# A change to a kernel

A Trainium2 kernel in raw Bass. Each change is traced through the code before it is run; then its result is given, and at the end why.

## The inputs

From the reference program:

~~~python
D_MODEL = 1024
BATCH = 1
SEQ = 256
DEPTH = 2
N_HEADS = 8
N_KV_HEADS = 2
HEAD_DIM = 64
GQA_GROUP = N_HEADS // N_KV_HEADS
ATTN_WIDTH = N_HEADS * HEAD_DIM
KV_WIDTH = N_KV_HEADS * HEAD_DIM
WINDOW = 128
BLOCK = 128
ROPE_THETA = 500000.0
ROT_DIM = HEAD_DIM // 4
POOL_SIZES = (2, 4, 8, 16)
POOL_WIDTH = D_MODEL // 2
POOL_GROUP = POOL_WIDTH // len(POOL_SIZES)
N_BRANCHES = 2
IN_WIDTH = ATTN_WIDTH + 2 * KV_WIDTH + POOL_WIDTH + N_BRANCHES * D_MODEL
D_FF = 2816
EPS = 1e-6
SSD_D_INNER = D_MODEL
SSD_HEADDIM = 64
SSD_HEADS = SSD_D_INNER // SSD_HEADDIM
SSD_GROUPS = 2
SSD_HPG = SSD_HEADS // SSD_GROUPS
SSD_STATE = 128
SSD_CONV = 4
SSD_CHUNK = 128
SSD_CONV_DIM = SSD_D_INNER + 2 * SSD_GROUPS * SSD_STATE
RET_HEADS = 4
RET_QK_DIM = 128
RET_HEAD_V = D_MODEL // RET_HEADS
RET_CHUNK = 128
ROPE_BASE = 10000.0
ATT_Q_HEADS = 16
ATT_KV_HEADS = 2
ATT_GROUP = ATT_Q_HEADS // ATT_KV_HEADS
ATT_HEAD_DIM = D_MODEL // ATT_Q_HEADS
ATT_BLOCK = 128
REL_BUCKETS = 32
def setup_inputs(seed=0):
    out = dict(first_inputs(seed))
    for name, value in second_inputs(seed + 1).items():
        if name != "x":
            out[name + "_2"] = value
    return out
def setup_inputs(seed=0):
    import zlib
    import numpy as np
    out = dict(_drawn_inputs(seed))
    spreads = {}
    factors = {'b_gate': 5.766, 'attn_sink': 8.0, 'attn_sinks_2': 6.973}
    for name, (base, spread) in spreads.items():
        noise = np.random.default_rng([zlib.crc32(name.encode()), seed]).standard_normal(out[name].shape)
        drawn = base * np.exp(spread * noise) if base else spread * noise
        out[name] = __import__('jax').numpy.asarray(drawn.astype(out[name].dtype))
    for name, factor in factors.items():
        out[name] = (out[name] * factor).astype(out[name].dtype)
    return out
~~~

## The kernel

This version passes the check below. Parts that the changes do not touch are left out, as marked.

~~~python
from contextlib import ExitStack
import numpy as np
import concourse.bass as bass
from concourse import mybir
ALU = mybir.AluOpType
ACT = mybir.ActivationFunctionType
AX = mybir.AxisListType
F32 = mybir.dt.float32
F32R = mybir.dt.float32r
ds = bass.ds
P = 128
EPS = 1e-6
# ... lines 13 to 23 left out
                if isinstance(places, int):
                    places = [(k + i) % n for i in range(places)]
                for i, place in enumerate(places):
                    self.total[place] += 1
                    self.at[name, i] = (place, self.total[place])
                k = places[-1] + 1
    def use(self, name, i=0):
        return self.at[name, i]
MIXER_UNITS = (21, 56)
# ... lines 33 to 39 stand in the diff
SPLITS = (
    [("mixp", 2), ("turn_y", 4)],
    [("turn_r", 4), ("turn_s", 4), ("turn_y", 4)],
)
CHUNKS = (
    [("q", (0,)), ("kv", (1,)), ("p", (0,)), ("gate", (1, 0, 1)), ("pv0", (0,)), ("gate_b", (1,)), ("br_p", (1, 1)),
     ("br_a", (0, 1))],
    [("rqk", (0, 1)), ("akv", (0,)), ("aq", (1, 0)), ("rv", (1, 0)), ("rg", (1, 0)), ("gate_r", (1, 0)), ("pv0", (1,)),
     ("br_r", (0, 1)), ("gate_a0", (0,)), ("pv1", (1,)), ("gate_a1", (0,)), ("xbc", (1, 0, 1)), ("br_a", (0, 1)),
# ... lines 49 to 67 left out
    last = {}
# ... lines 69 to 73 left out
        last=last,
        work=Table(4, every(WORK)),
# ... lines 76 to 81 left out
def build(nc, a):
    depth, dm, d_ff = a["ffn1_w1"].shape
    kd = dm // P
    half = dm // 2
# ... lines 86 to 102 left out
    with ExitStack() as ctx:
        def sb(name, shape, dt=F32):
            return ctx.enter_context(nc.sbuf_tensor(name, shape, dt))
        def sem(name):
            return ctx.enter_context(nc.semaphore(name))
# ... lines 108 to 115 left out
        after = nc.alloc_sbuf_tensor_at("after", [P, 16, 2, P], F32, offset=nc.sbuf_base - 2 * kd * 2 * P * 4)
        ident = sb("ident", [P, P])
        field = sb("field", [P, 14400])
# ... lines 119 to 142 left out
        decay = blk[:, 0:1024].rearrange("p (h q) -> p h q", h=4)
        rope2 = blk[:, 1024:1536].rearrange("p (r s n) -> p r s n", r=2, s=2)
        rel_bias = blk[:, 1536:5632].rearrange("p (h k) -> p h k", h=16)
        work = [ctx.enter_context(nc.psum_tensor(f"work{i}", [P, 512], F32)) for i in range(4)]
# ... lines 147 to 153 left out
        A = dict(
            gate=[view(0, 2, dm), view(2048, 2, dm)],
            qk=view(4096, 2, 640), v=view(5888, 2, P),
            p=view(6144, 2, 512),
            qT=view(7168, 8, 2 * P), e=lambda g, r, hp: view(9216 + 512 * (4 * r + hp), 2, 2 * P), pooled=view(13312, 4, 2 * P),
# ... lines 159 to 162 left out
        R = dict(qk=view(2048, 2, dm), v=view(4096, 2, dm), g=view(6144, 2, dm), qT=view(8192, 8, 2 * P),
# ... lines 164 to 172 left out
        B = dict(q=view(11776, 2, dm), oT=view(11776, 4, 2 * P), k=view(13824, 2, P), v=view(14080, 2, P),
                 kk=view(2048, 2, 2, P), kT=view(3072, 2, 2 * P), qT=view(8192, 8, 2 * P), gate=view(9728, 2, dm), e=places)
# ... lines 175 to 197 left out
        work_filled = [sem(f"work_filled{i}") for i in range(4)]
# ... lines 199 to 212 left out
        chunk_read = [sem(f"chunk_read{i}") for i in range(2)]
        exponents_bounded = sem("exponents_bounded")
        dve_step = sem("dve_step")
        rows_ready = sem("rows_ready")
# ... lines 217 to 222 left out
        probs_turned_low = sem("probs_turned_low")
        pv_done = sem("pv_done")
        out_hi = sem("out_hi")
        out_split = sem("out_split")
        gate_ready = sem("gate_ready")
        mixed_ready = sem("mixed_ready")
        table_ready = sem("table_ready")
        scratch_stored = sem("scratch_stored")
# ... lines 231 to 236 stand in the diff
        padded_ready = sem("padded_ready")
        conv_ready = sem("conv_ready")
        xc_ready = sem("xc_ready")
        sums_ready = sem("sums_ready")
        sums_stored = sem("sums_stored")
        sums_loaded = [sem(f"sums_loaded{i}") for i in range(4)]
        after_ready = sem("after_ready")
        decay_ready = sem("decay_ready")
# ... lines 245 to 269 left out
        def count(kind, block, l, name, i=0):
            return T[kind].use((block, l, name), i)
# ... lines 272 to 304 left out
        def chunk_count(block, l, name, i=0, r=1):
            pair, n = count("chunks", block, l, name, i)
            return pair, n * 2 + (r + 1)
        def hidden_slot(step):
            return 0 if step % 2 else 2
        def events(block, l, per, k):
            return l * per[block] + (per[0] * depth if block else 0) + k
        PASSES, ROWS, GATES = (1, 2), (0, 2), (8, 12)
        def key_tiles(block, r):
            return 2 if not block or r else 1
        def gain(name):
            return {"f1": 0, "m": 8, "f2": 16, "s": 24, "ret": 32}[name]
        block_ = ctx.enter_context(nc.Block())
        @block_.sync
        def _(sp):
            def load(pos, parts):
# ... lines 321 to 324 left out
                for dst, src in parts(raw[:, at, :]):
                    sp.dma_start(dst, src).then_inc(raw_loaded[at], 16)
# ... lines 327 to 329 left out
            def gate_up(block, name, l, j, k0):
                wg, wu, off, _ = w_f[block, name]
                def parts(dst):
                    d = dst.rearrange("p (t s n) -> p t s n", t=4, s=2)
# ... lines 334 to 336 left out
            def down(block, name, l, j):
                wd = a[w_f[block, name][3]].rearrange("l (t p) n -> l t p n", p=P)
                def parts(dst):
                    d = dst.rearrange("p (t n) -> p t n", t=2)
                    return tuple((d[:, t, :], wd[l, j * 2 + t, :, :]) for t in range(2))
                return parts
            def small(block, l, name):
# ... lines 344 to 348 left out
                if block:
                    src = {"f1": "ffn1_post_g_2", "f2": "ffn2_post_g_2", "m": "mix_post_g_2"}[name]
                    sp.dma_start(post[:, :], a[src][ds(l, 1), :].partition_broadcast(P)).then_inc(post_loaded, 16)
# ... lines 352 to 357 left out
            def mixer_small(block, l):
                if not block:
                    for dst, src in ((band, "band"), (window, "window")):
                        sp.dma_start(dst, a[src]).then_inc(blk_loaded, 16)
# ... lines 362 to 367 left out
            def ffn(block, name, l, between=lambda j: None):
# ... lines 369 to 371 left out
                else:
                    for t in (0, 2):
                        for dst, src in gate_up(block, name, l, 0, 0)(raw[:, 0, :]):
                            sp.dma_start(dst[:, t:t + 2, :], src[:, t:t + 2, :]) \
# ... lines 376 to 387 left out
            def whole(name, l, k0, c0, cols=512, kts=4):
                def parts(dst):
                    d = dst[:, 0:kts * cols].rearrange("p (t n) -> p t n", t=kts)
# ... lines 391 to 408 left out
            def mixer2(l):
# ... lines 410 to 415 left out
                def branch(i, between=lambda: None):
                    w = a["w_branch_2"].rearrange("l m (t p) n -> l m p t n", p=P)
                    for c in range(2):
                        for k in (0, 4):
                            def parts(dst, c=c, k=k):
                                d = dst.rearrange("p (t n) -> p t n", t=4)
# ... lines 422 to 441 left out
                def again():
                    pair, n = chunk_count(1, l, "gate_r", 1)
                    sp.wait_ge(chunk_read[pair], n)
# ... lines 445 to 463 left out
            def second_block(j):
                if j == 1:
                    for dst, src in ((decay, a["decay"]), (rope2, a["rope2"])):
                        sp.dma_start(dst, src).then_inc(blk_loaded, 16)
# ... lines 468 to 479 left out
            for r in range(2):
                for c in range(2):
                    sp.wait_ge(h_ready, h_count(len(stages), r, c))
                    sp.dma_start(a["out"][0, r * P:(r + 1) * P, c * half:(c + 1) * half],
                                 h[:, r, c * half:(c + 1) * half]).then_inc(stored, 16)
            sp.wait_ge(stored, 64)
        @block_.gpsimd
        def _(pool):
# ... lines 488 to 490 left out
            def power(dst, src, n):
                nc.gpsimd.tensor_tensor(dst, src, minus_half[:, 0:1], ALU.pow).then_inc(rs_ready, 1)
# ... lines 493 to 540 left out
        def _(pe):
# ... lines 542 to 555 left out
            def turn(block, l, name, src, pairs, wait):
                for i in pairs:
# ... lines 558 to 560 left out
                    transposes(bank, src, 2 * i * P).then_inc(work_filled[bank], 1)
            def turned(block, l, name, i):
                bank, n = count("work", block, l, name, i)
                pe.wait_ge(work_read[bank], n + 1)
# ... lines 565 to 670 left out
            def part(block, l, name, i, q, pos, r, x, kts=4, cols=512, units=2, turn_name=None):
                pair, n = count("chunks", block, l, name, i)
                if q == 0:
                    pe.wait_ge(chunk_read[pair], n * 2 - 1 + r)
                slot, nu = unit_count(pos)
                pe.wait_ge(unit_split[slot], nu + 1)
                for t in range(kts):
                    kt = kts * q + t
                    if turn_name and r == 0 and kt % 2 == 0:
                        turned(block, l, turn_name, kt // 2)
# ... lines 681 to 687 left out
            def project_out(block, l, pos):
                def rows(c, q, r, turn_name=None):
# ... lines 690 to 692 left out
                    if q == 0:
                        pair, n = T["last"][block, l][r]
                        pe.wait_ge(chunk_read[pair], n + c + 1)
                    for t in range(4):
                        kt = 4 * q + t
                        if turn_name and kt % 2 == 0:
                            turned(block, l, turn_name, kt // 2)
# ... lines 700 to 711 left out
            def fill(block, l, name, i=0):
                bank, n = count("work", block, l, name, i)
                pe.wait_ge(work_read[bank], n)
                return work[bank], work_filled[bank]
# ... lines 716 to 729 left out
            def probs_turned(block, l, g, r, e):
                nk = key_tiles(block, r)
                for hp in range(4):
                    bank, filled = fill(block, l, f"probsT{g}{r}", hp)
                    pe.wait_ge(probs_scaled, events(block, l, [8 * n for n in PASSES], 8 * g + 4 * r + hp + 1))
# ... lines 735 to 739 left out
            def values(block, l, g, r, e, v, kv):
                nk = key_tiles(block, r)
                pair, n = count("chunks", block, l, f"pv{g}")
                pe.wait_ge(chunk_read[pair], n * 2)
                if not block and not r:
                    pe.wait_ge(probs_turned_low, l + 1)
                for i in range(0, 4, 2):
                    for s in range(2):
                        if block or r:
                            turned(block, l, f"probsT{g}{r}", i + s)
# ... lines 750 to 758 left out
            def turn_mixed(block, l, c):
                turn(block, l, "turn_y", mixed2 if block else A["gate"][0], (2 * c, 2 * c + 1), lambda i: pe.wait_ge(
                    mixed_ready, events(block, l, (4, 4), 2 * c + 2)))
            def mixer1(l):
# ... lines 763 to 769 left out
                def both(name, i, q):
                    for r in range(2):
                        rows(name, i, q, r)
# ... lines 773 to 775 left out
                both("gate", 0, 0)
                pe.wait_ge(blk_loaded, events(0, l, (48, 48), 48))
                pair, n = chunk_count(0, l, "p")
                pe.wait_ge(chunk_read[pair], n)
# ... lines 780 to 789 left out
                for i in range(2):
                    bank, filled = fill(0, l, "mixp", i)
                    turned(0, l, "pool", i)
# ... lines 793 to 797 left out
                both("gate", 1, 0)
                pe.wait_ge(qk_turned, l + 1)
                scores(0, l, 0, 0, lambda hp: A["qT"][:, hp, :], lambda hp: A["qT"][:, 4 + hp // 2, :])
                both("gate", 1, 1)
                scores(0, l, 0, 1, lambda hp: A["qT"][:, hp, :], lambda hp: A["qT"][:, 4 + hp // 2, :])
                both("gate", 2, 0)
                both("gate", 2, 1)
                both("gate_b", 0, 0)
                both("gate_b", 0, 1)
                probs_turned(0, l, 0, 1, A["e"])
                turned(0, l, "mixp", 0)
                turned(0, l, "mixp", 1)
                both("br_p", 0, 0)
# ... lines 811 to 814 left out
                pair, n = chunk_count(0, l, "pv0")
                pe.wait_ge(chunk_read[pair], n)
                both("br_a", 0, 0)
# ... lines 818 to 821 left out
            def mixer2(l):
# ... lines 823 to 826 left out
                def transposed(name, src, tiles, k0=0):
                    for i in range(tiles // 2):
                        bank, n = count("work", 1, l, name, k0 + i)
                        pe.wait_ge(work_read[bank], n)
                        transposes(bank, src, 2 * i * P).then_inc(work_filled[bank], 1)
                def half(name, c, q, first, r, x=xt, turn_name=None):
                    part(1, l, name, c, q, m + first + q, r, x, turn_name=turn_name)
                def both(name, c, q, first, x=xt, turn_name=None):
                    for r in range(2):
                        half(name, c, q, first, r, x, turn_name)
                pair, _ = count("chunks", 1, l, "rqk")
                first_chunk(number[1, l, "m"], m, lambda r: acc[2 * pair + r][:, :])
                chunk("rqk", 1, 2)
# ... lines 840 to 867 stand in the diff
                    probs_turned(1, l, g, r, B["e"])
                def gather(g, r):
                    values(1, l, g, r, B["e"], B["v"], lambda hp: g)
                attend(0, 0)
                chunk("rg", 0, 14)
                for c in range(2):
                    pair, n = chunk_count(1, l, "rv", c)
                    pe.wait_ge(chunk_read[pair], n)
                for i in range(4):
                    r, hp = divmod(i, 2)
                    bank, filled = fill(1, l, "ret", i)
                    for s in range(2):
                        hd = 2 * hp + s
                        turned(1, l, "decay", hd)
                        v = slice(hd * 256, hd * 256 + 256)
                        last = nc.tensor.matmul(bank[:, s * 256:(s + 1) * 256], R["w"][:, hd, r * P:(r + 1) * P],
                                                R["v"][:, 0, v], start=True, stop=not r)
                        if r:
                            last = nc.tensor.matmul(bank[:, s * 256:(s + 1) * 256], R["w"][:, hd, 2 * P:3 * P],
                                                    R["v"][:, 1, v], start=False, stop=True)
# ... lines 888 to 890 left out
                both("gate_r", 0, 0, 18)
                attend(0, 1)
                both("gate_r", 0, 1, 18)
                both("gate_r", 1, 0, 20)
                gather(0, 0)
                turn(1, l, "turn_r", R["g"], range(4), lambda i: pe.wait_ge(ret_ready, l + 1))
                both("gate_r", 1, 1, 20)
                turn_probs(0, 1)
                both("br_r", 0, 0, 22, yt, "turn_r")
                gather(0, 1)
                attend(1, 0)
                both("br_r", 0, 1, 22, yt, "turn_r")
                both("br_r", 1, 0, 24, yt)
                attend(1, 1)
                both("br_r", 1, 1, 24, yt)
                both("gate_a0", 0, 0, 26)
                turn_probs(1, 0)
                both("gate_a0", 0, 1, 26)
                gather(1, 0)
                turn_probs(1, 1)
                both("gate_a1", 0, 0, 28)
                gather(1, 1)
                both("gate_a1", 0, 1, 28)
# ... lines 914 to 923 left out
                def turn_xbc(pairs):
                    for i in pairs:
                        bank, n = count("work", 1, l, "xbcT", i)
                        pe.wait_ge(work_read[bank], n)
                        transposes(bank, S["rows"], 2 * i * P).then_inc(work_filled[bank], 1)
                pe.wait_ge(out_split, l + 1)
                both("br_a", 0, 0, 36, yt)
                pair, n = chunk_count(1, l, "xbc", 2)
                pe.wait_ge(chunk_read[pair], n)
                turn_xbc(range(4))
                pair, n = chunk_count(1, l, "pv1")
                pe.wait_ge(chunk_read[pair], n)
                both("br_a", 0, 1, 36, yt)
# ... lines 937 to 948 left out
                both("z", 1, 0, 42)
                turn_xs(1)
                both("z", 1, 1, 42)
# ... lines 952 to 964 left out
                def weigh(hd):
                    pair, n = count("chunks", 1, l, "ys", hd // 8)
                    if hd % 8 == 0:
                        pe.wait_ge(chunk_read[pair], n * 2)
# ... lines 969 to 977 left out
                half("gate_s", 0, 0, 44, 0)
                half("gate_s", 0, 0, 44, 1)
                carried()
                heads(range(0, 3))
                half("gate_s", 0, 1, 44, 0)
                heads(range(3, 6))
                half("gate_s", 0, 1, 44, 1)
                heads(range(6, 8))
                half("gate_s", 1, 0, 46, 0)
                heads(range(8, 11))
                half("gate_s", 1, 0, 46, 1)
                heads(range(11, 16))
                half("gate_s", 1, 1, 46, 0)
                turn(1, l, "turn_s", S["y"], range(4), lambda i: pe.wait_ge(y_ready, 2 * l + (1 + i // 2)))
                half("gate_s", 1, 1, 46, 1)
                chunk("br_s", 0, 48, yt, "turn_s")
                both("br_s", 1, 0, 50, yt)
                turn_mixed(1, l, 0)
                both("br_s", 1, 1, 50, yt)
# ... lines 997 to 1003 left out
        def _(act):
# ... lines 1005 to 1020 left out
            def turn_hi(block, l, name, pairs, dst, k0, scale):
                for i in pairs:
                    bank, n = count("work", block, l, name, i)
                    act.wait_ge(work_filled[bank], n)
                    for t in range(2):
                        s = vec[:, scale[2 * i + t]:scale[2 * i + t] + 1] if isinstance(scale, list) else scale
                        last = nc.scalar.activation(dst[:, k0 + 2 * i + t, :], work[bank][:, t * 256:(t + 1) * 256],
                                                    ACT.Copy, scale=s)
                    last.then_inc(hi_turned, 1)
            def squares(src, k, to):
                for r in range(2):
                    last = nc.scalar.activation(to[:, r * dm:(r + 1) * dm], src[:, r, :], ACT.Square,
# ... lines 1033 to 1037 left out
            def square_out(stage, pos, r):
                slot, n = used_count(pos, r)
                summed, m = half_count(stage, r)
                for c in range(2):
# ... lines 1042 to 1046 left out
                    nc.scalar.activation(junk[:, i * half:(i + 1) * half], acc[i][:, :], ACT.Square,
                                         scale=dm ** -0.5, accum_out=sq[:, i:i + 1]).then_inc(out_squared, 1)
            def square_added(r):
                for c in range(2):
                    act.wait_ge(h_added, 2 * r + c + 1)
                    i = 2 * r + c
                    last = nc.scalar.activation(junk[:, i * half:(i + 1) * half], h[:, r, c * half:(c + 1) * half],
# ... lines 1054 to 1165 left out
            def take(block, l, name, i, pos, parts, func=ACT.Copy):
                pair, _ = count("chunks", block, l, name, i)
                for r in range(2):
                    slot, n = used_count(pos, r)
                    act.wait_ge(unit_used[slot], n)
                    for cols, dst in parts:
                        last = nc.scalar.activation(dst(r), acc[2 * pair + r][:, cols], func, scale=rs[:, r:r + 1])
                    last.then_inc(chunk_read[pair], 1)
            def copy_bank(block, l, name, i, dst):
                bank, n = count("work", block, l, name, i)
                act.wait_ge(work_filled[bank], n)
                nc.scalar.copy(dst, work[bank][:, :].rearrange("p (t n) -> p t n", t=2)).then_inc(work_read[bank], 1)
            def gate(block, l, name, i, g, k):
                pair, _ = count("chunks", block, l, name, i)
                for r in range(2):
                    act.wait_ge(chunk_read[pair], chunk_count(block, l, name, i, r)[1])
                    nc.scalar.activation(g[:, r, :], g[:, r, :], ACT.Tanh, scale=0.5).then_inc(gate_ready, 1)
            def softmax(block, l, g, r, e):
                cols = P * key_tiles(block, r)
                act.wait_ge(tops_ready, events(block, l, [2 * n for n in PASSES], 2 * g + r + 1))
# ... lines 1186 to 1192 left out
            def scale_probs(block, l, g, r, e):
                act.wait_ge(inv_ready, events(block, l, [2 * n for n in PASSES], 2 * g + r + 1))
# ... lines 1195 to 1199 left out
            def values_high(block, l, g):
                pair, _ = count("chunks", block, l, f"pv{g}")
                for c in range(2):
                    act.wait_ge(pv_done, events(block, l, [4 * n for n in PASSES], 4 * g + 2 + c + 1))
                    nc.scalar.copy(yt_hi[:, 4 + 2 * c:6 + 2 * c, :], acc[2 * pair + c][:, :].rearrange("p (t n) -> p t n", t=2)) \
                        .then_inc(out_hi, 1)
            def copy_probs(block, l, g, r, e):
                n = 2 * P * key_tiles(block, r)
                for hp in range(4):
                    bank, m = count("work", block, l, f"probsT{g}{r}", hp)
                    act.wait_ge(work_filled[bank], m)
                    nc.scalar.copy(e(g, r, hp).rearrange("p s n -> p (s n)"), work[bank][:, 0:n]).then_inc(work_read[bank], 1)
            def mixer1(l):
                m = first_unit[0, l, "m"]
                at = [m + 4]
                def through(u):
                    while at[0] <= m + u:
                        split(at[0])
                        at[0] += 1
                act.wait_ge(scratch_stored, 16 * PIECES)
                act.wait_ge(rs_ready, norm_count(0, l, "pre_m", 1))
                take(0, l, "q", 0, m + 1, [(slice(0, 512), lambda r: A["qk"][:, r, 0:512])])
                through(5)
                take(0, l, "kv", 0, m + 2, [(slice(0, P), lambda r: A["qk"][:, r, 512:640]),
# ... lines 1224 to 1227 left out
                for i in range(2):
                    copy_bank(0, l, "pool", i, A["pooled"][:, 2 * i:2 * i + 2, :])
# ... lines 1230 to 1253 left out
            def mixer2(l):
# ... lines 1255 to 1260 left out
                def through(u):
                    ahead(m + u + 1 - at[0])
                def rows(name, c, last, dst, func=ACT.Copy):
                    take(1, l, name, c, m + last, [(slice(0, 512), lambda r: dst[:, r, c * 512:(c + 1) * 512])], func)
                ahead(1)
                act.wait_ge(rs_ready, norm_count(1, l, "pre_m", 1))
                rows("rqk", 0, 1, R["qk"])
                through(5)
                rows("rqk", 1, 3, R["qk"])
                through(6)
                take(1, l, "akv", 0, m + 5, [(slice(0, P), lambda r: B["k"][:, r, :]),
                                             (slice(P, 2 * P), lambda r: B["v"][:, r, :]),
                                             (slice(2 * P, KV), lambda r: dt_x[:, r, :])])
                through(8)
# ... lines 1275 to 1288 stand in the diff
                softmax(1, l, 0, 0, B["e"])
                act.wait_ge(dt_abs_ready, l + 1)
                nc.scalar.activation(dt_e[:, :, :], dt_abs[:, :, :], ACT.Exp, scale=-1.0)
                nc.scalar.activation(a_exp, row[:, 16:32], ACT.Exp).then_inc(dt_exp_ready, 1)
                through(17)
                scale_probs(1, l, 0, 0, B["e"])
                rows("rg", 0, 15, R["g"], ACT.Silu)
                through(19)
                rows("rg", 1, 17, R["g"], ACT.Silu)
                copy_probs(1, l, 0, 0, B["e"])
                through(21)
                softmax(1, l, 0, 1, B["e"])
                through(22)
                gate(1, l, "gate_r", 0, mixed2[:, :, 0:512], 0)
                scale_probs(1, l, 0, 1, B["e"])
                turn_hi(1, l, "turn_r", range(4), yt_hi, 0, [gain("ret") + t for t in range(kd)])
                through(23)
                copy_probs(1, l, 0, 1, B["e"])
# ... lines 1307 to 1309 left out
                for c in range(2):
                    act.wait_ge(pv_done, events(1, l, [4 * n for n in PASSES], 2 + c + 1))
                    nc.scalar.copy(B["oT"][:, 2 * c:2 * c + 2, :], acc[2 * pair + c][:, :].rearrange("p (t n) -> p t n", t=2)) \
                        .then_inc(chunk_read[pair], 1)
                through(25)
                softmax(1, l, 1, 0, B["e"])
                through(27)
                scale_probs(1, l, 1, 0, B["e"])
                softmax(1, l, 1, 1, B["e"])
                through(28)
                scale_probs(1, l, 1, 1, B["e"])
                through(29)
                copy_probs(1, l, 1, 0, B["e"])
                slot, n = used_count(m + 25)
                act.wait_ge(unit_used[slot], n)
                pair, n = chunk_count(1, l, "pv0")
                act.wait_ge(chunk_read[pair], n)
                nc.scalar.copy(yt_hi[:, 0:4, :], B["oT"]).then_inc(out_hi, 1)
                through(30)
                copy_probs(1, l, 1, 1, B["e"])
                gate(1, l, "gate_a0", 0, B["gate"][:, :, 0:512], 4)
                values_high(1, l, 1)
                through(32)
                gate(1, l, "gate_a1", 0, B["gate"][:, :, 512:1024], 6)
# ... lines 1334 to 1340 left out
                def take_xbc(i):
                    bank, n = count("work", 1, l, "xbcT", i)
                    act.wait_ge(work_filled[bank], n)
# ... lines 1344 to 1424 left out
        def _(dve):
# ... lines 1426 to 1430 left out
            for i in range(2):
                dve.sem_inc(chunk_read[i], 2)
# ... lines 1433 to 1475 left out
            def add(stage, pos, r, by, signal):
                for c in range(2):
                    summed(stage, pos, r, c)
                    hh = h[:, r, c * half:(c + 1) * half]
# ... lines 1480 to 1556 left out
            def ffn(block, name, l):
# ... lines 1558 to 1566 left out
                def turn_blocks(step):
                    dve.wait_ge(hidden_ready, silus_before + 2 * step + 2)
                    for i in range(4):
                        for o in range(4):
                            src = hid[32 * i:32 * i + 32, :, :].rearrange("p r (t n) -> p t r n", t=2)
                            dst = hid_t[32 * o:32 * o + 32, :, :].rearrange("p t (r n) -> p t r n", r=2)
# ... lines 1573 to 1618 left out
            def add_bias(block, l, name, i, pos, g, slot_, c, rows=range(2)):
                pair, _ = count("chunks", block, l, name, i)
                for r in rows:
                    slot, n = used_count(pos, r)
                    dve.wait_ge(unit_used[slot], n)
                    nc.vector.scalar_tensor_tensor(g[:, r, :], acc[2 * pair + r][:, :], rs[:, r:r + 1],
                                                   bias[:, slot_, c * half:(c + 1) * half], ALU.mult, ALU.add) \
                        .then_inc(chunk_read[pair], 1)
            def place_k(kk, k):
                for r in range(2):
                    last = nc.vector.tensor_copy(kk[:, r, :, :].rearrange("p g (s d) -> p g s d", s=2),
                                                 k(r).rearrange("p (g d) -> p g d", g=2).unsqueeze(2).broadcast_to([P, 2, 2, 64]))
                return last
            def mask_scores(block, l, g, r, e, by_head, sink):
                cols = P * key_tiles(block, r)
                for hp in range(4):
                    bank, n = count("work", block, l, f"scores{g}{r}", hp)
                    dve.wait_ge(work_filled[bank], n)
# ... lines 1637 to 1648 left out
            def values_low(block, l, g):
                pair, _ = count("chunks", block, l, f"pv{g}")
                for c in range(2):
                    dve.wait_ge(out_hi, events(block, l, (2, 3), (block + c + 1)))
                    nc.vector.tensor_tensor(yt_lo[:, 4 + 2 * c:6 + 2 * c, :],
                                            acc[2 * pair + c][:, :].rearrange("p (t n) -> p t n", t=2),
                                            yt_hi[:, 4 + 2 * c:6 + 2 * c, :].bitcast(F32), ALU.subtract) \
                        .then_inc(chunk_read[pair], 1)
            def gated(block, l, name, c, pos, g, k, rows=range(2)):
                pair, _ = count("chunks", block, l, name, c)
                dve.wait_ge(gate_ready, events(block, l, GATES, k))
                for r in rows:
                    slot, n = used_count(pos, r)
                    dve.wait_ge(unit_used[slot], n)
                    gg = g[:, r, c * half:(c + 1) * half]
                    nc.vector.scalar_tensor_tensor(gg, gg, 1.0, acc[2 * pair + r][:, :], ALU.add, ALU.mult) \
                        .then_inc(chunk_read[pair], 1)
            def mixer1(l):
# ... lines 1667 to 1670 left out
                def through(u):
                    while at[0] <= m + u:
                        split(at[0])
                        at[0] += 1
# ... lines 1675 to 1677 left out
                def turn_q():
                    for o in range(4):
                        for i in range(4):
                            x = A["qk"][32 * i:32 * i + 32, :, 0:512].rearrange("p r (t n) -> p t r n", t=4)
                            y = A["qT"][32 * o:32 * o + 32, 0:4, :].rearrange("p t (r n) -> p t r n", r=2)
                            nc.vector.transpose(y[:, :, :, 32 * i:32 * i + 32], x[:, :, :, 32 * o:32 * o + 32])
                def turn_k():
                    for o in range(4):
                        c = 32 * (o % 2)
                        for i in range(4):
                            x = A["qk"][32 * i:32 * i + 32, :, 512:640].rearrange("p r (g n) -> p g r n", g=2)
                            y = A["qT"][32 * o:32 * o + 32, 4:6, :].rearrange("p g (r n) -> p g r n", r=2)
                            last = nc.vector.transpose(y[:, :, :, 32 * i:32 * i + 32], x[:, :, :, c:c + 32])
                    last.then_inc(qk_turned, 1)
                def turn_probs(outs):
                    dve.wait_ge(probs_scaled, events(0, l, [8 * n for n in PASSES], 4))
                    for o in outs:
# ... lines 1695 to 1701 left out
                pair, n = chunk_count(0, l, "kv")
                dve.wait_ge(chunk_read[pair], n)
                heads = [A["qk"][:, r, :].rearrange("p (h d) -> p h d", d=64) for r in range(2)]
# ... lines 1705 to 1719 left out
                dve.wait_ge(bias_loaded[0], events(0, l, (16, 32), 16))
# ... lines 1721 to 1724 left out
                dve.wait_ge(blk_loaded, events(0, l, (48, 48), 48))
# ... lines 1726 to 1730 left out
                dve.wait_ge(bias_loaded[1], events(0, l, (16, 16), 16))
# ... lines 1732 to 1745 left out
                for c in range(2):
                    for r in range(2):
                        gated(0, l, "br_a", c, m + 15 + c, A["gate"][0], 2 * c + 2, (r,))
                        pair, n = chunk_count(0, l, "br_a", c, r)
                        dve.wait_ge(chunk_read[pair], n)
                        g = [A["gate"][i][:, r, c * half:(c + 1) * half] for i in range(2)]
# ... lines 1752 to 1756 left out
            def mixer2(l):
# ... lines 1758 to 1765 left out
                def through(u):
                    ahead(m + u + 1 - at[0])
# ... lines 1768 to 1770 left out
                pair, n = chunk_count(1, l, "rqk", 1)
                dve.wait_ge(chunk_read[pair], n)
                pair, n = chunk_count(1, l, "rqk", 0)
                dve.wait_ge(chunk_read[pair], n)
                for r in range(2):
                    x = R["qk"][:, r, :].rearrange("p (h d) -> p h d", h=8)
                    a_, b_ = R["rope"]
                    wide = lambda i, c0, c1: rope2[:, r, i, c0:c1].unsqueeze(1).broadcast_to([P, 8, c1 - c0])
                    mark(tt(a_, x, wide(0, 0, P), ALU.mult))
                    mark(tt(b_[:, :, 0:64], x[:, :, 64:P], wide(1, 0, 64), ALU.mult))
                    mark(tt(b_[:, :, 64:P], x[:, :, 0:64], wide(1, 64, P), ALU.mult))
                    settle()
                    last = tt(x, a_, b_, ALU.add)
                    if not r:
                        mark(last)
# ... lines 1786 to 1791 stand in the diff
                mark(tt(dt_x, dt_x, row[:, 0:16].unsqueeze(1).broadcast_to([P, 2, 16]), ALU.add))
# ... lines 1793 to 1800 stand in the diff
                    bank, n = count("work", 1, l, "decay", i)
                    dve.wait_ge(work_filled[bank], n)
# ... lines 1803 to 1808 stand in the diff
                                row[:, 48 + 8 * g:56 + 8 * g])
                mask(0, 0)
                through(17)
                for i in range(4):
                    bank, n = count("work", 1, l, "ret", i)
                    dve.wait_ge(work_filled[bank], n)
                    for s in range(2):
                        mark(nc.vector.bn_stats(bn[:, 2 * i + s, :], work[bank][:, s * 256:(s + 1) * 256]))
                settle()
# ... lines 1818 to 1821 left out
                for i in range(4):
                    r, hp = divmod(i, 2)
                    bank, n = count("work", 1, l, "ret", i)
                    for s in range(2):
                        hd = 2 * hp + s
                        last = ts(R["v"][:, r, hd * 256:(hd + 1) * 256], work[bank][:, s * 256:(s + 1) * 256],
# ... lines 1828 to 1830 left out
                for c in range(2):
                    pair, n = chunk_count(1, l, "rg", c)
                    dve.wait_ge(chunk_read[pair], n)
                dve.wait_ge(ret_rstd_ready, l + 1)
                for i in range(4):
                    bank, n = count("work", 1, l, "ret", i)
                    dve.wait_ge(work_read[bank], n + 1)
                for r in range(2):
                    for hd in range(4):
                        g = R["g"][:, r, hd * 256:(hd + 1) * 256]
                        last = stt(g, R["v"][:, r, hd * 256:(hd + 1) * 256], ret_rstd[:, 4 * r + hd:4 * r + hd + 1], g,
# ... lines 1842 to 1846 left out
                dve.wait_ge(bias_loaded[0], events(1, l, (16, 32), 16))
                add_bias(1, l, "gate_r", 0, m + 19, mixed2[:, :, 0:512], 0, 0)
                through(22)
                turn_lo(1, l, "turn_r", range(4), yt_hi, yt_lo, 0, [gain("ret") + t for t in range(kd)])
# ... lines 1851 to 1861 left out
                dve.wait_ge(bias_loaded[1], events(1, l, (16, 16), 16))
                add_bias(1, l, "gate_a0", 0, m + 27, B["gate"][:, :, 0:512], 1, 0)
                through(30)
                dve.wait_ge(out_hi, events(1, l, (2, 3), 1))
                tt(yt_lo[:, 0:4, :], B["oT"], yt_hi[:, 0:4, :].bitcast(F32), ALU.subtract).then_inc(out_split, 1)
                values_low(1, l, 1)
                through(31)
                add_bias(1, l, "gate_a1", 0, m + 29, B["gate"][:, :, 512:1024], 1, 1)
# ... lines 1870 to 1895 left out
                dve.wait_ge(work_filled[bank], n)
# ... lines 1897 to 1917 left out
                def mix_a(c):
                    for name in ("br_r", "br_a"):
                        pair, n = chunk_count(1, l, name, c)
                        dve.wait_ge(chunk_read[pair], n)
                    g = [x[:, :, c * half:(c + 1) * half] for x in (mixed2, B["gate"])]
# ... lines 1923 to 1925 left out
                gated(1, l, "br_a", 0, m + 37, B["gate"], 6)
                mix_a(0)
                convolve(1)
                gated(1, l, "br_a", 1, m + 39, B["gate"], 8)
# ... lines 1930 to 1934 left out
                def rows_xs(c):
                    for r in range(2):
                        bank, n = count("work", 1, l, "xsT", 2 * c + r)
                        dve.wait_ge(work_filled[bank], n)
                        src = work[bank][:, :].rearrange("p (h d) -> p h d", h=8)
                        put = lambda k: S[k][:, r, c * 512:(c + 1) * 512].rearrange("p (h d) -> p h d", h=8)
                        by = lambda v: v.unsqueeze(2).broadcast_to([P, 8, 64])
                        mark(tt(put("xdt"), src, by(dt[:, r, 8 * c:8 * c + 8]), ALU.mult))
                        tt(put("skip"), src, by(row[:, 32 + 8 * c:40 + 8 * c]), ALU.mult).then_inc(work_read[bank], 1)
# ... lines 1944 to 1949 left out
                for g in range(2):
                    bank, n = count("work", 1, l, "cb", g)
                    dve.wait_ge(work_filled[bank], n)
                    if not g:
                        dve.wait_ge(work_filled[count("work", 1, l, "cb", 1)[0]], count("work", 1, l, "cb", 1)[1])
                    blocks = work[bank][:, 0:3 * P].rearrange("p (i q) -> p i q", i=3)[:, 0:3:2, :]
                    tt(S["cb"][:, g, 0:2 * P].rearrange("p (i q) -> p i q", i=2), blocks,
# ... lines 1957 to 1961 left out
                def carry(g):
                    bank, n = count("work", 1, l, "mid", g)
                    dve.wait_ge(work_filled[bank], n)
# ... lines 1965 to 1975 left out
                def skipped(g):
# ... lines 1977 to 1980 left out
                    for r in range(2):
                        tt(S["y"][:, r, c], acc[2 * pair + r][:, :], S["skip"][:, r, c], ALU.add) \
                            .then_inc(chunk_read[pair], 1)
                def outputs(g):
                    c = slice(g * 512, (g + 1) * 512)
                    pair, n = chunk_count(1, l, "ys", g)
                    dve.wait_ge(chunk_read[pair], n)
                    if not g:
                        for z in range(2):
                            pair, n = chunk_count(1, l, "z", z)
                            dve.wait_ge(chunk_read[pair], n)
# ... lines 1992 to 2008 left out
                dve.wait_ge(bias_loaded[0], events(1, l, (16, 32), 32))
# ... lines 2010 to 2026 left out
                dve.wait_ge(gate_ready, events(1, l, GATES, 12))
# ... lines 2028 to 2030 left out
                for c in range(2):
                    pair, _ = count("chunks", 1, l, "br_s", c)
                    for r in range(2):
# ... lines 2034 to 2036 left out
                        stt(gg, acc[2 * pair + r][:, :], rp[:, r:r + 1], gg, ALU.mult, ALU.mult) \
                            .then_inc(chunk_read[pair], 1)
                    pair, n = chunk_count(1, l, "br_s", c)
                    dve.wait_ge(chunk_read[pair], n)
# ... lines 2041 to 2053 left out
def constants():
# ... lines 2055 to 2057 left out
    def rope(base, n):
        c, s = np.cos(ang(base, n)).astype(f), np.sin(ang(base, n)).astype(f)
        both = np.stack([np.concatenate([c, c], 1), np.concatenate([-s, s], 1)], 1)
        return np.ascontiguousarray(both.reshape(2, P, 2, n).transpose(1, 0, 2, 3), dtype=f)
# ... lines 2062 to 2069 left out
    decay = np.stack([np.where(diff >= 0, np.exp(np.maximum(diff, 0) * np.log(1.0 - 2.0 ** (-5.0 - i))), 0.0)
# ... lines 2071 to 2117 left out
~~~

## The check

Each version is built for the chip and then run in the instruction-level simulator with its race detector on. The run must end, and the outputs must be finite and agree with the reference within bounds. A version can fail by a data race, a semaphore race, a deadlock, NaN or inf, wrong values, a read of memory that it has not written, or a refusal by the build. The simulator fills memory that was never written with NaN and refuses most reads of bytes that still belong to an earlier tile.

## Change 1, to the kernel above

~~~diff
--- before.py
+++ after.py
@@ -33,7 +33,7 @@
 WORK = (
     [("pool", 2), ("mixp", 2), ("scores00", 4), ("scores01", 4), ("probsT01", 4),
      ("turn_y", 4)],
-    [("rqkT", 4), ("decay", 4), ("qkT", 5), ("scores00", 4), ("ret", 4), ("probsT00", 4), ("scores01", 4), ("turn_r", 4),
+    [("decay", 4), ("qkT", 1), ("scores00", 4), ("ret", 4), ("probsT00", 4), ("scores01", 4), ("turn_r", 4),
      ("probsT01", 4), ("scores10", 4), ("scores11", 4), ("probsT10", 4), ("probsT11", 4),
      ("acs", 1), ("xbcT", 6), ("xsT", 4), ("cb", 2), ("mid", 2), ("turn_s", 4), ("turn_y", 4)],
 )
@@ -231,6 +231,8 @@
         ret_var_ready = sem("ret_var_ready")
         ret_rstd_ready = sem("ret_rstd_ready")
         ret_ready = sem("ret_ready")
+        rqk_turned = sem("rqk_turned")
+        att_turned = sem("att_turned")
         dt_abs_ready = sem("dt_abs_ready")
         dt_exp_ready = sem("dt_exp_ready")
         da_ready = sem("da_ready")
@@ -840,28 +842,23 @@
                 chunk("akv", 0, 4, cols=KV)
                 chunk("aq", 0, 6)
                 chunk("aq", 1, 8)
-                pe.wait_ge(rows_ready, events(1, l, ROWS, 1))
-                transposed("rqkT", R["qk"], 8)
-                half("rv", 0, 0, 10, 0)
-                half("rv", 0, 0, 10, 1)
+                both("rv", 0, 0, 10)
+                both("rv", 0, 1, 10)
+                pe.wait_ge(rqk_turned, l + 1)
                 for i in range(4):
                     bank, filled = fill(1, l, "decay", i)
-                    turned(1, l, "rqkT", i // 2)
-                    turned(1, l, "rqkT", 2 + i // 2)
                     nc.tensor.matmul(bank[:, 0:2 * P], R["qT"][:, 4 + i, 0:P], R["qT"][:, i, :], start=True, stop=True)
                     nc.tensor.matmul(bank[:, 2 * P:3 * P], R["qT"][:, 4 + i, P:2 * P], R["qT"][:, i, P:2 * P],
                                      start=True, stop=True).then_inc(filled, 1)
-                both("rv", 0, 1, 10)
                 for c in range(2):
                     pair, n = chunk_count(1, l, "aq", c)
                     pe.wait_ge(chunk_read[pair], n)
-                transposed("qkT", B["q"], 8)
                 both("rv", 1, 0, 12)
                 pe.wait_ge(rows_ready, events(1, l, ROWS, 2))
-                transposed("qkT", B["kk"].rearrange("p r g n -> p r (g n)"), 2, 4)
+                transposed("qkT", B["kk"].rearrange("p r g n -> p r (g n)"), 2)
                 both("rv", 1, 1, 12)
-                for i in range(5):
-                    turned(1, l, "qkT", i)
+                turned(1, l, "qkT", 0)
+                pe.wait_ge(att_turned, l + 1)
                 def attend(g, r):
                     scores(1, l, g, r, lambda hp: B["qT"][:, 4 * g + hp, :], lambda hp: B["kT"][:, g, :])
                 def turn_probs(g, r):
@@ -1275,14 +1272,10 @@
                 rows("aq", 0, 7, B["q"])
                 through(10)
                 rows("aq", 1, 9, B["q"])
-                for i in range(4):
-                    copy_bank(1, l, "rqkT", i, R["qT"][:, 2 * i:2 * i + 2, :])
                 through(13)
                 rows("rv", 0, 11, R["v"])
-                for i in range(4):
-                    copy_bank(1, l, "qkT", i, B["qT"][:, 2 * i:2 * i + 2, :])
                 through(14)
-                copy_bank(1, l, "qkT", 4, B["kT"])
+                copy_bank(1, l, "qkT", 0, B["kT"])
                 through(15)
                 rows("rv", 1, 13, R["v"])
                 through(16)
@@ -1786,6 +1779,15 @@
                         settle()
                         through(8)
                 last.then_inc(rows_ready, 1)
+                def blocks(src, dst, outs):
+                    for o in outs:
+                        for i in range(4):
+                            x = src[32 * i:32 * i + 32, :, :].rearrange("p r (t n) -> p t r n", t=8)
+                            y = dst[32 * o:32 * o + 32, :, :].rearrange("p t (r n) -> p t r n", r=2)
+                            last = nc.vector.transpose(y[:, :, :, 32 * i:32 * i + 32], x[:, :, :, 32 * o:32 * o + 32])
+                    return last
+                dve.wait_ge(rows_ready, events(1, l, ROWS, 1))
+                blocks(R["qk"], R["qT"], (0,))
                 through(9)
                 pair, n = chunk_count(1, l, "akv")
                 dve.wait_ge(chunk_read[pair], n)
@@ -1793,8 +1795,8 @@
                 settle()
                 stt(dt_abs, dt_x, -1.0, dt_x, ALU.mult, ALU.max).then_inc(dt_abs_ready, 1)
                 through(11)
-                bank, n = count("work", 1, l, "rqkT", 3)
-                dve.wait_ge(work_filled[bank], n)
+                blocks(R["qk"], R["qT"], (1, 2, 3)).then_inc(rqk_turned, 1)
+                dve.wait_ge(rqk_turned, l + 1)
                 place_k(B["kk"], lambda r: B["k"][:, r, :]).then_inc(rows_ready, 1)
                 through(12)
                 for i in range(4):
@@ -1803,6 +1805,13 @@
                     tt(R["w"][:, i, 0:2 * P], work[bank][:, 0:2 * P], decay[:, i, :], ALU.mult)
                     tt(R["w"][:, i, 2 * P:3 * P], work[bank][:, 2 * P:3 * P], decay[:, i, 0:P], ALU.mult) \
                         .then_inc(work_read[bank], 1)
+                through(13)
+                for c in range(2):
+                    pair, n = chunk_count(1, l, "aq", c)
+                    dve.wait_ge(chunk_read[pair], n)
+                blocks(B["q"], B["qT"], (0, 1))
+                through(14)
+                blocks(B["q"], B["qT"], (2, 3)).then_inc(att_turned, 1)
                 through(15)
                 def mask(g, r):
                     mask_scores(1, l, g, r, B["e"], lambda r, hs: rel_bias[:, 8 * g:8 * g + 8, (0 if r else P):2 * P][:, hs, :],
~~~

### Trace

1. The diff, hunk by hunk.
- `WORK`: `rqkT` (4 uses) is dropped and `qkT` goes from 5 uses to 1. This shifts the use counts of the PSUM banks `work[0..3]`.
- Two semaphores are added: `rqk_turned` and `att_turned`.
- PE: `transposed("rqkT")`, the q part of `transposed("qkT")`, the `rows_ready` wait 1 and the matching `turned` waits are removed. `both("rv", 0, 1, 10)` moves ahead of `decay`. Waits on the two new semaphores are added.
- ACT: the `copy_bank` calls into `R["qT"]` and `B["qT"]` are removed, and the `kT` copy index goes from 4 to 0.
- DVE: `blocks` is added, with the first call `R["qk"]` to `R["qT"]` for o=0.
- DVE: o=1..3 follow, and the wait on `work_filled` of `rqkT` is replaced by a wait on `rqk_turned`.
- DVE: `blocks(B["q"], B["qT"])` is added, then `att_turned`.

2. Layout in `field`, in floats per partition. `R["qk"]` is 2048..4096 and `R["qT"]` is 8192..10240. `B["qT"]` is 8192..10240, the same bytes as `R["qT"]`. `B["q"]` is 11776..13824. `B["kk"]` is 2048..2560 and `B["kT"]` is 3072..3584, both inside `R["qk"]`. No allocation is added.

3. Values of `blocks`. `x[p,t,r,n]` is `src[32i+p, r, 128t+n]`, and `y[p,t,r,n]` is `dst[32o+p, t, 128r+n]`.
- o=0, i=0: columns 128t..128t+31 of tokens 0..31 go to partitions 0..31, columns 128r..128r+31.
- o=1, i=2: columns 128t+32..63 of tokens 64..95 go to partitions 32..63, columns 128r+64..95.
- o=3, i=3: the last corner.

So `dst[d,t,128r+tok] = src[tok,r,128t+d]`, and all 16 blocks are covered. The Trainium skill, "VectorE: DVE Perf Modes", states that the DVE transposes 32×32 blocks into SBUF. Each instruction here has one fp32 SBUF input, 32 partitions from a quadrant start, and three free dims [8,2,32]. The two-input hang rule therefore does not apply. The matmul reads `R["qT"][:, i, :]` as [d, 256 tokens], which matches.

4. Is `R["qk"]` complete before the first transpose? The rope add ends with `last.then_inc(rows_ready, 1)`, and row 0 was settled earlier. `events(1, l, ROWS, 1)` with `ROWS = (0, 2)` gives 1 at l=0 and 3 at l=1. The rope increment is the first of two per layer, so `dve.wait_ge(rows_ready, ...)` meets it exactly.

5. Who last touched 8192..10240 before `blocks(..., (0,))`? In the previous layer `B["gate"]` (9728..11776) lies there. The new writes sit behind the rope and the `rqk` chunk reads of this layer, and so behind the whole intervening feed-forward stage. The place of `R["rope"]` is left out. Its last read is the add that `rows_ready` signals, so an alias with it is ordered too.

6. `place_k` overwrites 2048..2560 of `R["qk"]`. The old guard waited for the PE transposes. The new readers are DVE transposes, and `dve.wait_ge(rqk_turned, l + 1)` stands directly before `place_k`. The increment sits on the last transpose of a FIFO queue, one per layer, so the values are 1 and 2.

ACT writes `B["kT"]` after `work_filled` of `qkT`. That follows the PE wait `rows_ready` 2 (values 2 and 4), which follows `place_k`. The overwrite of 3072..3584 is ordered by that chain.

7. PE `decay` matmuls read `R["qT"]` behind `pe.wait_ge(rqk_turned, l + 1)`, which covers the o=0 group issued earlier on the same queue.

8. `B["qT"]` overwrites `R["qT"]`. Can a transpose land while a `decay` matmul still reads? The DVE loop waits on `work_filled[bank]` for `decay` i=0..3 before the new code. For i=3 the increment is on the last matmul. The Trainium skill, "PSUM — Partial Sum Buffer", states that matmuls complete in program order. All eight reads are therefore finished before `blocks(B["q"], B["qT"], (0, 1))`.

9. `B["q"]` is written by ACT `rows("aq", c, ...)`, with an increment of `chunk_read[pair]` per row. The DVE waits on `chunk_count(1, l, "aq", c)` for c=0 and c=1, which is `n*2+2`, the second row. With `("aq", (1, 0))`, the next uses of those pairs are `rv` 0 and `rv` 1, both incremented by ACT later in its queue. The count is reached only by the `aq` rows.

`B["oT"]` later overwrites 11776..12800 after `pv_done`. That is downstream of the scores and so of `att_turned`. The scores read `B["qT"]` after `pe.wait_ge(att_turned, l + 1)` and `kT` after `turned(1, l, "qkT", 0)`.

10. Removed waits on ACT. The `qkT` copies ordered ACT behind `decay`. `rows("rv", 0, 11, R["v"])` writes 4096..6144, outside every moved buffer, and waits on its own `unit_used`. The following `copy_bank` waits on a PE instruction issued after `decay`.

11. Bank rotation. The block-1 list had 74 uses and now has 66. Eight fewer leaves the rotation modulo 4 unchanged after `qkT`. Taking the start as bank k:
- `decay` still uses k..k+3.
- The single `qkT` uses k, where old index 4 lay.
- It waits for `work_read[k]` at n, which the DVE gives after the `decay` 0 products.

Every remaining use keeps one fill and one read increment, and the removed uses lost both. With `k0=0` and `tiles // 2 = 1`, PE and ACT both look up index 0. Any other lookup of `rqkT` would lie in lines left out; none is printed.

12. Deadlock from moving `rv` 0, q=1 ahead of `decay`? It needs `unit_split` of unit m+11.
- DVE: `through(11)` comes before `blocks(1,2,3)` and the `decay` waits.
- ACT: after `rows("aq", 1, 9)` it goes straight to `through(13)`. That row needs unit m+9 used, which PE issued earlier.
- `chunk_read` for `rv` 0 needs `aq` 0 taken, which is earlier on ACT.

The body of `split` is left out. If a split waits for an earlier unit's use, the deepest look-ahead is the DVE's `through(11)` after units up to m+9 and ACT's `through(13)`. ACT's splits 11, 12 and 13 come in order, so 11 is not held by 13.

13. Later points. `both("rv", 1, 0, 12)` needs unit 12, split by the DVE before the `decay` loop. `rv` 1, q=1 needs unit 13; the new `through(13)` follows that loop. The DVE's `through(14)` precedes `att_turned`, and any slot it needs belongs to units below 14. PE issues all of those before `pe.wait_ge(att_turned)`, so no cycle closes through it. `through` uses `ahead(m + u + 1 - at[0])`, and 12, 13, 14, 15 rise monotonically.

14. Weighing. No printed line shows a fault. The riskiest new access is the DVE write of `B["qT"]` over `R["qT"]`, closed by `dve.wait_ge(work_filled[bank], n)` for `decay` 3. Next is `place_k` over `R["qk"]`, closed by `dve.wait_ge(rqk_turned, l + 1)`. The remaining doubt lies in the unprinted `split` and the places of `R["w"]` and `R["rope"]`. The version is expected to pass.

Verdict before the run: it passes the check (chance of passing: 82 in 100).

### Result

The version passed the check.

## Why change 1 passed

A near version failed with a data race:

~~~text
RaceCondition: Single-core race (core 0)
WRITE(field) without proper synchronization with prior op READ(field) which is DVE instruction #1600, but this WRITE is only synchronized with DVE instructions through #1596.
Prior Instruction I-20017 : DVE StreamTranspose out=[dt.float32@field_set+468992:[[14400, 32], [128, 16], [1, 32]]] in=[dt.float32@field_set+2080:[[14400, 32], [128, 8], [1024, 2], [1, 32]]] 
Current Instruction I-20029 : DVE TensorCopy out=[dt.float32@field_set+2048:[[14400, 128], [1, 256]]] in=[dt.float32@field_set+13824:[[14400, 128], [64, 2], [0, 2], [1, 64]]] 
~~~

From that version to this one:

~~~diff
--- before.py
+++ after.py
@@ -1797,4 +1797,5 @@
                 through(11)
                 blocks(R["qk"], R["qT"], (1, 2, 3)).then_inc(rqk_turned, 1)
+                dve.wait_ge(rqk_turned, l + 1)
                 place_k(B["kk"], lambda r: B["k"][:, r, :]).then_inc(rows_ready, 1)
                 through(12)
~~~

The weakest place is `place_k`. It writes `B["kk"]` (floats 2048..2560 of `field`) over `R["qk"]` (2048..4096), which the new DVE transposes read just before. In the original kernel the readers were PE transposes, and a wait on `work_filled` of `rqkT` 3 protected the write. The change replaces it with `dve.wait_ge(rqk_turned, l + 1)`; the increment sits on the last of the twelve transposes of `blocks(R["qk"], R["qT"], (1, 2, 3))`.

The near version lacks that wait. I-20017 reads at 2080 = 2048 + 32 and writes at 468992 = 32 × 14400 + 8192, so it is o=1, i=0, the first of the twelve. I-20029 writes 256 floats at 2048 from 13824 (`B["k"]`), the r=0 copy of `place_k`. The range 2048..2304 holds 2080..2112 and 2208..2240, which the transpose reads.

The deciding rule comes from the message: the race detector requires a wait or an explicit drain for a write after a read even with both on the DVE. The Trainium skill, "VectorE: DVE Perf Modes", measures only the same-engine read after write; this pair on the chip is not run.

Another overwrite, `B["qT"]` over `R["qT"]`, stands behind `dve.wait_ge(work_filled[bank], n)` for `decay` 3.

The trace in hindsight. Step 6 decided it: it named `place_k` over `R["qk"]` and the wait on `rqk_turned`, the line the near version lacks. Step 14 ranked that risk second.

Step 11 is false in "had 74 uses and now has 66": the lists sum to 76 and 68. The difference of eight, and so the rotation argument, stands.

Steps 2, 5, 11, 12 and 13 rested partly on left-out lines: `view`, the place of `R["rope"]`, `Table` and `split`. The pass settles, for the simulator only, the doubts about `split`, `R["w"]`, `R["rope"]` and a stray `rqkT` lookup.

To carry over. When a reader of an SBUF region moves from the PE to the DVE, find every later write that aliases the region and check that the removed wait has a successor, also when the writer is on the DVE itself.
